# A change to a kernel

A Trainium2 kernel in raw Bass. Each change is traced through the code before it is run; then its result is given, and at the end why.

## The inputs

From the reference program:

~~~python
D_MODEL = 1024
BATCH = 1
SEQ = 1024
DEPTH = 1
D_MIX = D_MODEL
A_HEADS = 8
A_HEAD_DIM = 64
D_A = A_HEADS * A_HEAD_DIM
B_GROUPS = 8
B_GROUP_DIM = 64
D_B = B_GROUPS * B_GROUP_DIM
D_IN = 2 * D_A + D_B
CHUNK = 128
N_EXPERTS = 64
TOP_K = 8
N_EXPERT_GROUPS = 8
TOPK_GROUPS = 4
D_EXPERT = 256
D_SHARED = 256
ROUTED_SCALE = 2.5
EXPERT_BLOCK = 128
EPS = 1e-6
kernel_name = "hybrid_sgu_fnet_moe_encoder"
_drawn_inputs = setup_inputs
def setup_inputs(seed: int = 0) -> dict:
    key = jax.random.key(seed)
    ks = jax.random.split(key, 22)
    f32 = jnp.float32
    L = DEPTH
    def nrm(k, shape, scale):
        return jax.random.normal(k, shape, f32) * scale
    return {
        "x": jax.random.normal(ks[0], (BATCH, SEQ, D_MODEL), f32),
        "norm1_g": 1.0 + nrm(ks[1], (L, D_MODEL), 0.01),
        "w_in": nrm(ks[2], (L, D_MODEL, D_IN), D_MODEL ** -0.5),
        "sgu_ln_g": 1.0 + nrm(ks[3], (L, D_A), 0.01),
        "sgu_ln_b": nrm(ks[4], (L, D_A), 0.02),
        "w_spatial": nrm(ks[5], (L, A_HEADS, CHUNK, CHUNK), CHUNK ** -0.5),
        "b_spatial": 1.0 + nrm(ks[6], (L, A_HEADS, CHUNK), 0.01),
        "out_norm_a_g": 1.0 + nrm(ks[7], (L, D_A), 0.01),
        "out_norm_b_g": 1.0 + nrm(ks[8], (L, D_B), 0.01),
        "w_out": nrm(ks[9], (L, D_MIX, D_MODEL), D_MIX ** -0.5),
        "norm2_g": 1.0 + nrm(ks[10], (L, D_MODEL), 0.01),
        "w_router": nrm(ks[11], (L, D_MODEL, N_EXPERTS), D_MODEL ** -0.5),
        "router_bias": nrm(ks[12], (L, N_EXPERTS), 0.01),
        "w_gate": nrm(ks[13], (L, N_EXPERTS, D_MODEL, D_EXPERT), D_MODEL ** -0.5),
        "w_up": nrm(ks[14], (L, N_EXPERTS, D_MODEL, D_EXPERT), D_MODEL ** -0.5),
        "w_down": nrm(ks[15], (L, N_EXPERTS, D_EXPERT, D_MODEL), D_EXPERT ** -0.5),
        "ws_gate": nrm(ks[16], (L, D_MODEL, D_SHARED), D_MODEL ** -0.5),
        "ws_up": nrm(ks[17], (L, D_MODEL, D_SHARED), D_MODEL ** -0.5),
        "ws_down": nrm(ks[18], (L, D_SHARED, D_MODEL), D_SHARED ** -0.5),
        "final_norm_g": 1.0 + nrm(ks[19], (D_MODEL,), 0.01),
    }
def setup_inputs(seed=0):
    import zlib
    import numpy as np
    out = dict(_drawn_inputs(seed))
    spreads = {}
    factors = {}
    for name, (base, spread) in spreads.items():
        noise = np.random.default_rng([zlib.crc32(name.encode()), seed]).standard_normal(out[name].shape)
        drawn = base * np.exp(spread * noise) if base else spread * noise
        out[name] = __import__('jax').numpy.asarray(drawn.astype(out[name].dtype))
    for name, factor in factors.items():
        out[name] = (out[name] * factor).astype(out[name].dtype)
    return out
~~~

## The kernel

This version passes the check below. Parts that the changes do not touch are left out, as marked.

~~~python
from contextlib import ExitStack
import concourse.bass as bass
from concourse import mybir
P = 128
D = 1024
S = 1024
NC = S // P
KD = D // P
DA = 512
NH = 8
HD = DA // NH
NE = 64
TOPK = 8
NG = 8
GE = NE // NG
TOPG = 4
F = 256
KF = F // P
RSCALE = 2.5
EPS = 1e-6
MAXCH = S // P
NITEM = (S * TOPK) // P + NE
TAB = NITEM + 8
GATED = D + NE
ROWS = S + P
FAR = 2048
BIG = 3.0e38
TURN = 3
GU_PARTS = 2
ALU = mybir.AluOpType
ACT = mybir.ActivationFunctionType
AX = mybir.AxisListType
# ... lines 33 to 39 left out
def build(nc, x, g1, w_in, ln_g, ln_b, wsT, bsT, ga, gb, w_out, g2, w_router, rbias, wg, wu, wd,
          sg, su, sd, dft_pos, dft_ch, gf, out, hn_d, y_d):
    ctx = ExitStack()
    with ctx:
        top = [nc.sbuf_base]
        def place(name, shape, dt, at=None):
            size = 2 if dt in (BF16, F16) else 4
            n = size
            for s in shape[1:]:
                n *= s
            n = (n + 31) // 32 * 32
            if at is None:
                at = top[0]
                top[0] += n
            return nc.alloc_sbuf_tensor_at(name, shape, dt, offset=at)
        base0 = top[0] = (top[0] + 63) // 64 * 64
        KB = 1024
        X_AT = base0
        T_AT = X_AT + 32 * KB
        W_AT = T_AT + 32 * KB
        U_AT = W_AT + 48 * KB
        V_AT = U_AT + 16 * KB
        Z_AT = V_AT + 16 * KB
        S_AT = Z_AT + 16 * KB
        D_AT = S_AT + 8 * KB
        R_AT = D_AT + 8 * KB
        top[0] = R_AT + 12 * KB
        xh = place("xh", [P, NC, D], F32, X_AT)
        T = place("T", [P, KD, S], F32, T_AT)
# ... lines 69 to 79 left out
        U = place("U", [P, 8, 4, P], F32, W_AT + 32 * KB)
# ... lines 81 to 88 left out
        V = place("V", [P, 2, 4, 2, P], F32, S_AT)
# ... lines 90 to 103 left out
        raw_gu = place("raw_gu", [P, 2, 2, KD, F], F32, U_AT)
        raw_dn = place("raw_dn", [P, 2, KF, D], F32, Z_AT)
        w_gu = place("w_gu", [P, 2, 2, 2, KD, F], F32R, X_AT)
        w_dn = place("w_dn", [P, 2, 2, KF, D], F32R, W_AT)
        s_tmp = place("s_tmp", [P, 2, 512], F32, W_AT + 24 * KB)
        Xg = place("Xg", [P, TURN, GATED], F32, W_AT + 32 * KB)
        xTh = place("xTh", [P, KD, P], F32R, R_AT)
        ob = place("ob", [P, TURN, D], F32, S_AT)
        xTl = place("xTl", [P, KD, P], F32R, R_AT + 4 * KB)
        g2_row = place("g2_row", [P, D], F32)
        idx_all = place("idx_all", [P, TAB], I32, top[0] - 4 * KB)
        row_all = place("row_all", [P, TAB], I32, top[0] - 3 * KB)
        le = place("le", [P, 4, NE], F32, top[0] - 2 * KB)
        dch = place("dch", [P, 3, 2, P], F32)
        C_AT = top[0] - 3 * KB
# ... lines 119 to 121 left out
        hh = place("hh", [P, F], F32, C_AT + KB)
        hTh = place("hTh", [P, KF, P], F32R, C_AT + 2 * KB)
        wsp = place("wsp", [P, NH, P], F32)
        M_AT = top[0] - 4 * KB
# ... lines 126 to 139 left out
        wr_sb = place("wr_sb", [P, KD, NE], F32)
        hTl = place("hTl", [P, KF, P], F32R, top[0] - 2 * KB)
        rb_row = place("rb_row", [P, NE], F32)
        tri = place("tri", [P, P], BF16)
        triI = place("triI", [NE, NE], BF16)
        ones = place("ones", [P, P], BF16)
        ms = place("ms", [P, 5, NC], F32)
        rs = place("rs", [P, 5, NC], F32)
        bst = place("bst", [P, NC, 6], F32)
        bag = place("bag", [P, NC, 2], F32)
        vr = place("vr", [P, NC], F32)
        gidxf = place("gidxf", [P, NC, TOPG], F32)
        gi = place("gi", [P, NG], F32)
        gm = place("gm", [P, NC, NG], F32)
        gsum = place("gsum", [P, NC], F32)
        grec = place("grec", [P, NC], F32)
        pidx = place("pidx", [P, 1], F32)
        dump = place("dump", [P, 1], F32)
        nch = place("nch", [NE, 1 + MAXCH], F32)
        nchb = place("nchb", [NE, P], BF16)
        cols = place("cols", [P, 12], F32)
        tab = place("tab", [2, TAB], I32)
        ends = place("ends", [1, 8], I32)
        mhalf = place("mhalf", [P, 1], F32)
        gate = place("gate", [P, TURN], F32)
        zero = place("zero", [P, P], F32)
        idxg = place("idxg", [P, TURN], I32)
        idxs = place("idxs", [P, TURN], I32)
        assert top[0] <= nc.sbuf_usable_end, (top[0], nc.sbuf_usable_end)
        gf_row = place("gf_row", [P, D], F32, R_AT + 8 * KB)
        ya_in = place("ya_in", [P, NC, D], F32, U_AT)
        onehot = place("onehot", [P, TURN, S], F32R, Z_AT)
        ob_high = place("ob_high", [P, TURN, D], F32R, X_AT)
        ob_rest = [place("ob_rest0", [P, D], F32R, Z_AT + 12 * KB), place("ob_rest1", [P, D], F32R, S_AT + 12 * KB),
                   place("ob_rest2", [P, D], F32R, T_AT)]
        tok_row = place("tok_row", [P, S], F16, M_AT + KB)
        slot_col = place("slot_col", [P, TURN], F32, M_AT)
        ps = [ctx.enter_context(nc.psum_tensor(f"ps{i}", [P, 512], F32)) for i in range(6)]
        ps_out = ctx.enter_context(nc.psum_tensor("ps_out", [P, 1024], F32))
        ps += [ps_out[:, 0:512], ps_out[:, 512:1024]]
        def sem(name):
            return ctx.enter_context(nc.semaphore(name))
        s_x = [sem(f"rows_in{c}") for c in range(NC)]
        s_wi = [sem(f"w_in_uv_in{k}") for k in range(KD)]
        s_g1, s_wib, s_small, s_dft = sem("g1_in"), sem("w_in_b_in"), sem("small_in"), sem("dft_in")
        s_wo_in, s_sh_in, s_sd_in, s_gf = sem("w_out_in"), sem("shared_in"), sem("shared_down_in"), sem("gf_in")
        s_lr, s_eps = sem("v_rstd"), sem("eps_added")
        s_cst, s_mk, s_info = sem("consts_ready"), sem("const_made"), sem("table_rows")
        s_sq, s_r1, s_xs, s_t1, s_t1a, s_t1d = (sem(n) for n in (
            "sq1", "rstd1", "xn_rows", "xn_tr", "xn_evac_act", "xn_evac_dve"))
        s_za, s_ge, s_ln, s_vp, s_zb, s_ze = (sem(n) for n in (
            "za_done", "gelu_done", "ln_step", "v_ready", "zb_done", "zT_ready"))
        s_wih, s_wil, s_xth, s_xtl = (sem(n) for n in ("w_in_high", "w_in_rest", "xT_high", "xT_rest"))
        s_sg, s_ya, s_sqa, s_ra, s_yn, s_ta, s_tae = (sem(n) for n in (
            "sgu_done", "ya_ready", "sqa", "rstda", "ya_normed", "ya_tr", "ya_evac"))
        s_bf, s_v, s_va, s_vd, s_y, s_sqb, s_rb, s_yb, s_tb, s_tbe = (sem(n) for n in (
            "butterfly", "V_done", "V_evac_act", "V_evac_dve", "Y_done", "sqb", "rstdb", "yb_ready", "yb_tr",
            "yb_evac"))
        s_wo, s_hx, s_sq2, s_r2, s_hn, s_t3, s_t3a, s_t3d, s_rt, s_sc = (sem(n) for n in (
            "w_out_done", "h_ready", "sq2", "rstd2", "hn_rows", "hn_tr", "hn_evac_act", "hn_evac_dve", "router_done",
            "scores_ready"))
        s_woh, s_wol, s_ch, s_cl = (sem(n) for n in ("w_out_high", "w_out_rest", "cat_high", "cat_rest"))
# ... lines 202 to 209 left out
        s_pick, s_table, s_idx, s_gt, s_gi = (sem(n) for n in (
            "pick_ready", "table_chunk_done", "index_tables", "gate_kept", "gather_column"))
        s_ga = [sem(f"rows_gathered{u}") for u in range(TURN)]
        s_tr, s_xa, s_xd, s_gu, s_si, s_h, s_ht, s_he = (sem(n) for n in (
            "x_tr", "xT_act", "xT_dve", "gate_up", "silu", "h_rows", "h_tr", "hT_ready"))
        s_dn, s_oa, s_turn = sem("down_done"), sem("out_act"), sem("pool_turn")
        s_add = [sem(f"rows_added{u}") for u in range(TURN)]
        s_gu_in = [sem(f"gate_up_in{i}") for i in range(2)]
        s_dn_in = [sem(f"down_in{i}") for i in range(2)]
        s_rg, s_rd, s_turn_sp = sem("gate_up_landed"), sem("down_landed"), sem("sp_turn")
        s_hg, s_lg, s_hd, s_ld, s_hl = (sem(n) for n in ("gu_high", "gu_rest", "down_high", "down_rest", "hT_rest"))
        s_yl = [sem(f"y_last_in{c}") for c in range(NC)]
        s_oh, s_obh, s_obl = sem("onehot_ready"), sem("last_results_high"), sem("last_results_rest")
        s_tok, s_col = sem("token_row"), sem("last_slot_columns")
        s_lastmm, s_sum = sem("last_rows_done"), sem("last_rows_added")
        s_sqf, s_rf, s_of, s_ost = sem("sqf"), sem("rstdf"), sem("out_rows"), sem("out_stored")
# ... lines 226 to 234 left out
        def load_gu(eng, e, at):
            eng.dma_start(raw_gu[:, at, 0, :, :], wg[e].rearrange("(p k) f -> p k f", k=KD)).then_inc(s_gu_in[at], 16)
            eng.dma_start(raw_gu[:, at, 1, :, :], wu[e].rearrange("(p k) f -> p k f", k=KD)).then_inc(s_gu_in[at], 16)
        def load_dn(eng, e, at):
            eng.dma_start(raw_dn[:, at, :, :], wd[e].rearrange("(k p) d -> p k d", p=P)).then_inc(s_dn_in[at], 16)
        def gu_part(t, at, m):
            return t[:, bass.ds(at, 1), m, :, :].rearrange("p a k f -> p (a k) f")
        def turns(eng):
            return eng.value_load(ends[0:1, 0:1], min_val=NE // TURN, max_val=(NITEM + 1) // TURN)
        def last_turn(eng):
            return eng.value_load(ends[0:1, 1:2], min_val=NE // TURN - 1, max_val=(NITEM + 1) // TURN - 1)
        def last_item(eng):
            return eng.value_load(ends[0:1, 2:3], min_val=NE - 1, max_val=NITEM)
        def turns_less(eng, column, less):
            return eng.value_load(ends[0:1, column:column + 1], min_val=NE // TURN - less, max_val=(NITEM + 1) // TURN - less)
        def look(eng, row, i, top_val):
            return eng.value_load(tab[row:row + 1, bass.ds(i, 1)], min_val=0, max_val=top_val)
        def place_of(eng, e):
            return eng.snap((e + 1) % 2, min_val=0, max_val=1)
        block = ctx.enter_context(nc.Block())
        @block.sync
        def _(sp):
# ... lines 257 to 262 left out
            def next_x(c):
                sp.wait_ge(s_xs, c - 1)
                sp.dma_start(x_ring[:, c % 2, :], x_v[c]).then_inc(s_x[c], 16)
# ... lines 266 to 278 left out
            sp.wait_ge(s_cst, 1)
            sp.dma_start(dump_flat, zero[:, None, :].to_broadcast([P, KD, P])).then_inc(s_dz, 16)
            sp.dma_start(y2_flat, zero[:, None, :].to_broadcast([P, (ROWS // P) * KD, P])).then_inc(s_zst, 16)
            sp.wait_ge(s_za, 2 * NC)
            for c in range(NC):
# ... lines 284 to 302 left out
            sp.wait_ge(s_gu_in[1], 32)
            sp.sem_inc(s_rg, 1)
            def load_next_gu(e, at):
                sp.wait_ge(s_hg, (e - 1) * GU_PARTS)
                sp.sem_inc(s_turn_sp, 1)
                sp.wait_ge(s_lg, (e - 1) * GU_PARTS)
                sp.sem_inc(s_turn_sp, 1)
                load_gu(sp, e, at)
            def load_next_dn(e, at):
                sp.wait_ge(s_hd, (e - 1) * KF)
                sp.sem_inc(s_turn_sp, 1)
                sp.wait_ge(s_ld, (e - 1) * KF)
                sp.sem_inc(s_turn_sp, 1)
                load_dn(sp, e, at)
            def gu_landed(at, fills):
                sp.wait_ge(s_gu_in[at], fills * 32)
                sp.sem_inc(s_rg, 1)
            def dn_landed(at, fills):
                sp.wait_ge(s_dn_in[at], fills * 16)
                sp.sem_inc(s_rd, 1)
            gu_landed(0, 1)
            dn_landed(1, 1)
            def store_y0(c):
                sp.wait_ge(s_y0, c + 1)
                sp.dma_start(yv[c], xh[:, c, :]).then_inc(s_yst[c // 4], 16)
            store_y0(0)
            store_y0(1)
            load_next_gu(2, 1)
            for c in range(2, NC):
                store_y0(c)
            sp.wait_ge(s_idx, 2)
            sp.dma_start(gf_row[:, :], spread(gf, D)).then_inc(s_gf, 16)
            with sp.Fori(1, NE // 2 - 1) as t:
                load_next_gu(t * 2 + 1, 0)
                gu_landed(1, t + 1)
                load_next_dn(t * 2, 1)
                dn_landed(0, t)
                load_next_gu(t * 2 + 2, 1)
                gu_landed(0, t + 1)
                load_next_dn(t * 2 + 1, 0)
                dn_landed(1, t + 1)
            load_next_gu(NE - 1, 0)
            gu_landed(1, NE // 2)
            load_next_dn(NE - 2, 1)
            dn_landed(0, NE // 2 - 1)
            gu_landed(0, NE // 2)
            load_next_dn(NE - 1, 0)
            dn_landed(1, NE // 2)
            dn_landed(0, NE // 2)
            sp.wait_ge(s_hg, NE * GU_PARTS)
            sp.sem_inc(s_turn_sp, 1)
            sp.wait_ge(s_lg, NE * GU_PARTS)
            sp.sem_inc(s_turn_sp, 1)
            sp.wait_ge(s_hd, NE * KF)
            sp.sem_inc(s_turn_sp, 1)
            sp.wait_ge(s_ld, NE * KF)
            sp.sem_inc(s_turn_sp, 1)
            before_last = last_turn(sp)
            for u in range(TURN):
                sp.wait_ge(s_add[u], before_last * 16)
                sp.sem_inc(s_turn_sp, 1)
            for c in range(NC):
                sp.dma_start(ya_in[:, c, :], yv[c]).then_inc(s_x[c], 16)
            for c in range(NC):
                sp.wait_ge(s_of, c + 1)
                sp.dma_start(out_v[c], ya_in[:, c, :]).then_inc(s_ost, 16)
            sp.wait_ge(s_ost, 16 * NC)
        @block.tensor
        def _(pe):
            def turn_rows(src, banks, count=KD):
                for k in range(count):
                    last = pe.transpose(ps[banks[k // 4]][:, (k % 4) * P:(k % 4 + 1) * P], src[:, k:D:KD], ident[:, :])
                return last
            def turn_x(c):
                pe.wait_ge(s_xs, c + 1)
                if c >= 2:
                    pe.wait_ge(s_t1a, c - 1)
                    pe.wait_ge(s_t1d, c - 1)
                turn_rows(rows[:, c % 2, :], (0, 1) if c % 2 == 0 else (6, 7)).then_inc(s_t1, 1)
            def z_a_products(c, half, k):
                cols_ = slice(half * DA, (half + 1) * DA)
                high, rest = w_in_high[:, k, cols_], w_in_rest[:, k, cols_]
                for n, (x_, w_) in enumerate(((xt_high, high), (xt_high, rest), (xt_rest, high))):
                    mm = pe.matmul(ps[2 + 2 * (c % 2) + half][:, :], x_[:, c % 2, k, :], w_,
                                   start=(k == 0 and n == 0), stop=(k == KD - 1 and n == 2))
                return mm
            def z_a(c):
# ... lines 390 to 408 left out
            def z_b(g):
                th, et = g // 4, g % 4
                if g == 0:
                    pe.wait_ge(s_wib, 16)
                if g < 4:
                    pe.wait_ge(s_ge, 2 * (NC - 2) + g + 1)
                else:
                    pe.wait_ge(s_ze, g - 3)
                for k in range(KD):
                    mm = pe.matmul(ps[2 + g % 4][:, :], w_in_sb[:, k, 2 * DA + et * P:2 * DA + (et + 1) * P],
                                   T[:, k, th * 512:(th + 1) * 512], start=(k == 0), stop=(k == KD - 1))
                mm.then_inc(s_zb, 1)
# ... lines 421 to 462 left out
            def posn(s0):
                pe.wait_ge(s_va, s0 + 1)
                pe.wait_ge(s_vd, s0 + 1)
                if s0 < 2:
                    pe.wait_ge(s_tae, NC)
                else:
                    pe.wait_ge(s_yb, s0 - 1)
                for ri in range(2):
                    mm = pe.matmul(ps[s0 % 2][:, :], dpos[:, ri, s0, :], V[:, s0 % 2, :, ri, :],
                                   start=(ri == 0), stop=(ri == 1))
                mm.then_inc(s_y, 1)
            def turn_b(s0):
                pe.wait_ge(s_yb, s0 + 1)
                if s0 >= 2:
                    pe.wait_ge(s_tbe, s0 - 1)
                for k in range(4):
                    tr = pe.transpose(ps[6 + s0 % 2][:, k * P:(k + 1) * P], yb[:, s0, k * P:(k + 1) * P], ident[:, :])
                tr.then_inc(s_tb, 1)
# ... lines 481 to 505 left out
            def turn_hn(c):
                pe.wait_ge(s_hn, c + 1)
                if c >= 1:
                    pe.wait_ge(s_t3a, c)
                    pe.wait_ge(s_t3d, c)
                turn_rows(rows[:, c % 2, :], (4, 5)).then_inc(s_t3, 1)
            def router(c):
                pe.wait_ge(s_t3a, c + 1)
                pe.wait_ge(s_t3d, c + 1)
                if c >= 2:
                    pe.wait_ge(s_sc, c - 1)
                for k in range(KD):
                    mm = pe.matmul(ps[6 + c % 2][:, 0:NE], T[:, k, c * P:(c + 1) * P], wr_sb[:, k, :],
                                   start=(k == 0), stop=(k == KD - 1))
                mm.then_inc(s_rt, 1)
# ... lines 521 to 527 left out
            def s_gate_up(q, j):
                th, ft = q // 2, q % 2
                if q >= 2 and j == 0:
                    pe.wait_ge(s_hm, q - 1)
                for k in range(KD):
                    mm = pe.matmul(ps[2 * (q % 2) + j][:, :], sgu_w[:, j, k, ft * P:(ft + 1) * P],
                                   T[:, k, th * 512:(th + 1) * 512], start=(k == 0), stop=(k == KD - 1))
                if j == 1:
                    mm.then_inc(s_q, 1)
            def s_down(c):
                if c >= 2:
                    pe.wait_ge(s_y0, c - 1)
                for half, bank in enumerate(((0, 4), (6, 7))[c % 2]):
                    for k in range(KF):
                        mm = pe.matmul(ps[bank][:, :], hsT[:, k, c * P:(c + 1) * P],
                                       sd_w[:, k, half * 512:(half + 1) * 512], start=(k == 0), stop=(k == KF - 1))
                mm.then_inc(s_sdn, 1)
            def table(c):
                pe.wait_ge(s_pick, c + 1)
                for k in range(TOPK):
                    mm = pe.matmul(ps[5][:, 0:TAB], pick[:, c % 2, k, :], mark[:, c % 2, k, :],
                                   start=(c == 0 and k == 0), stop=(c == NC - 1 and k == TOPK - 1))
                mm.then_inc(s_table, 1)
# ... lines 551 to 584 left out
            def turn_item(u, fills):
                pe.wait_ge(s_ga[u], 16 * fills)
                turn_rows(Xg[:, u, :], (1, 2)).then_inc(s_tr, 1)
            def gate_up(i, e, at):
                pe.wait_ge(s_hg, (e + 1) * GU_PARTS)
                pe.wait_ge(s_lg, (e + 1) * GU_PARTS)
                pe.wait_ge(s_xd, 2 * i + 2)
                for k in range(KD):
                    for x_, part in ((xTh, 0), (xTh, 1), (xTl, 0)):
                        mm = pe.matmul(ps[3][:, :], x_[:, k, :], w_gu[:, bass.ds(at, 1), part, :, k, :],
                                       start=(k == 0 and part == 0 and x_ is xTh), stop=(k == KD - 1 and x_ is xTl))
                mm.then_inc(s_gu, 1)
            def down(i, e, at, first=False):
                pe.wait_ge(s_hd, (e + 1) * 2)
                pe.wait_ge(s_ld, (e + 1) * 2)
                pe.wait_ge(s_hl, i + 1)
                if not first:
                    pe.wait_ge(s_oa, i)
                for half in range(2):
                    for k in range(KF):
                        for h_, part in ((hTh, 0), (hTh, 1), (hTl, 0)):
                            mm = pe.matmul(ps[6 + half][:, :], h_[:, k, :],
                                           w_dn[:, bass.ds(at, 1), part, k, half * 512:(half + 1) * 512],
                                           start=(k == 0 and part == 0 and h_ is hTh), stop=(k == KF - 1 and h_ is hTl))
                mm.then_inc(s_dn, 1)
            def turn_h(i):
                pe.wait_ge(s_h, i + 1)
                for k in range(KF):
                    tr = pe.transpose(ps[5][:, k * P:(k + 1) * P], hh[:, k * P:(k + 1) * P], ident[:, :])
                tr.then_inc(s_ht, 1)
            def expert(i):
                e = look(pe, 0, i, NE - 1)
                return e, place_of(pe, e)
            def item(i, u, turn, now, before, last_one=False):
                if not last_one:
                    turn_item((u + 1) % TURN, turn + 1 if u + 1 < TURN else turn + 2)
                if before:
                    down(i - 1, *before, first=isinstance(i, int) and i == 1)
                after_this = expert(i + 1)
                turn_h(i)
                if not last_one:
                    gate_up(i + 1, *after_this)
                return after_this
            def turn_of_items(turn, before, final=False):
                now = expert(turn * TURN)
                for u in range(TURN):
                    now, before = item(turn * TURN + u, u, turn, now, before, final and u == TURN - 1), now
                return before
            def last_rows(c, items):
                banks = ((0, 1), (2, 3), (4, 5))[c % 3]
                for half, bank in enumerate(banks):
                    for u in items:
                        for part, ob_ in enumerate((ob_high[:, u, :], ob_rest[u])):
                            mm = pe.matmul(ps[bank][:, :], onehot[:, u, c * P:(c + 1) * P],
                                           ob_[:, half * 512:(half + 1) * 512], start=(u == 0 and part == 0),
                                           stop=(u == TURN - 1 and part == 1))
                if TURN - 1 in items:
                    mm.then_inc(s_lastmm, 1)
            pe.wait_ge(s_sd_in, 16)
            pe.wait_ge(s_tab, 1)
            pe.wait_ge(s_hm, 4)
            for c in range(4):
                s_down(c)
            turn_item(0, 1)
            for c in range(4, NC):
                s_down(c)
            gate_up(0, *expert(0))
            pe.wait_ge(s_y0, NC)
            turn_of_items(0, None)
            last = last_item(pe)
            with pe.Fori(1, last_turn(pe)) as t:
                turn_of_items(t, expert(t * TURN - 1))
            two_less = turns_less(pe, 4, 2)
            turn_of_items(two_less + 1, expert(two_less * TURN + (TURN - 1)), final=True)
            down(last, *expert(last))
            pe.wait_ge(s_oh, TURN)
            pe.wait_ge(s_obh, TURN - 1)
            pe.wait_ge(s_obl, TURN - 1)
            for c in range(3):
                last_rows(c, range(TURN - 1))
            pe.wait_ge(s_obh, TURN)
            pe.wait_ge(s_obl, TURN)
            for c in range(3):
                last_rows(c, (TURN - 1,))
# ... lines 669 to 672 left out
        def _(act):
            def square(src, scale, norm, c, done):
                act.activation(junk[:, 0:src.shape[-1]], src, ACT.Square, scale=scale,
                               accum_out=ms[:, norm, c:c + 1]).then_inc(done, 1)
            def sq1(c):
                act.wait_ge(s_x[c], 16)
                if c:
                    act.wait_ge(s_sq, c)
                square(x_ring[:, c % 2, :], D ** -0.5, 0, c, s_sq)
            def evac_x(c):
                act.wait_ge(s_t1, c + 1)
                act.activation(T[:, 0:4, c * P:(c + 1) * P], ps[0 if c % 2 == 0 else 6][:, :].rearrange(
                    "p (k t) -> p k t", k=4), ACT.Copy).then_inc(s_t1a, 1)
            def gelu(c):
                for half, dst in enumerate((u_sb, v_sb)):
                    act.wait_ge(s_za, 2 * c + half + 1)
                    act.activation(dst[:, c, :], ps[2 + 2 * (c % 2) + half][:, :], ACT.Gelu).then_inc(s_ge, 1)
            def split_x(c):
                act.wait_ge(s_t1a, c + 1)
                act.wait_ge(s_t1d, c + 1)
                if c >= 2:
                    act.wait_ge(s_za, 2 * (c - 1))
                act.activation(xt_high[:, c % 2, :, :], T[:, :, c * P:(c + 1) * P], ACT.Copy).then_inc(s_xth, 1)
# ... lines 696 to 709 left out
            def evac_z(g):
                act.wait_ge(s_zb, g + 1)
                act.activation(zT[:, g % 4, (g // 4) * 512:(g // 4 + 1) * 512], ps[2 + g % 4][:, :],
                               ACT.Copy).then_inc(s_ze, 1)
# ... lines 714 to 752 left out
            def split_cat(c):
                if c < 2:
                    act.wait_ge(s_tae, NC)
                    act.wait_ge(s_tbe, NC)
                else:
                    act.wait_ge(s_wo, c - 1)
                act.activation(cat_high[:, c % 2, :, :], T[:, :, c * P:(c + 1) * P], ACT.Copy).then_inc(s_ch, 1)
# ... lines 760 to 783 left out
            def split_gu(at, parts):
                for m in parts:
                    act.activation(gu_part(w_gu[:, :, 0, :, :, :], at, m), gu_part(raw_gu, at, m), ACT.Copy).then_inc(s_hg, 1)
            def split_dn(at):
                for k in range(KF):
                    act.activation(w_dn[:, bass.ds(at, 1), 0, k, :], raw_dn[:, bass.ds(at, 1), k, :],
                                   ACT.Copy).then_inc(s_hd, 1)
            def silu(i):
                act.wait_ge(s_gu, i + 1)
                after(act, s_h, i)
                act.activation(hs[:, :], ps[3][:, 0:F], ACT.Silu).then_inc(s_si, 1)
            def evac_xT(i):
                act.wait_ge(s_tr, i + 1)
                for half in range(2):
                    act.activation(xTh[:, half * 4:half * 4 + 4, :], ps[1 + half][:, :].rearrange(
                        "p (k t) -> p k t", k=4), ACT.Copy).then_inc(s_xa, 1)
            def evac_out(i, u, turn):
                act.wait_ge(s_dn, i + 1)
                after(act, s_add[u], 16 * turn)
                act.activation(ob[:, u, :], ps_out[:, :], ACT.Copy).then_inc(s_oa, 1)
            def evac_h(i):
                act.wait_ge(s_ht, i + 1)
                act.activation(hTh[:, :, :], ps[5][:, 0:KF * P].rearrange("p (k t) -> p k t", k=KF),
                               ACT.Copy).then_inc(s_he, 1)
            def expert(i):
                both = look(act, 1, i, 2 * NE - 1)
                e = act.snap(both // 2, min_val=0, max_val=NE - 1)
                return act.snap(both % 2, min_val=0, max_val=1), e, place_of(act, e)
            def item(i, u, turn, coming, final=False):
                silu(i)
                if final:
                    if u + 1 < TURN:
                        evac_xT(i + 1)
                    evac_h(i)
                    evac_out(i - 1, (u - 1) % TURN, turn if u else turn - 1)
                    if u + 1 < TURN:
                        with act.If(coming[0] > 0):
                            act.wait_ge(s_rd, coming[1] + 1)
                            split_dn(coming[2])
                    return coming
                ahead = expert(i + 2)
                evac_xT(i + 1)
                if isinstance(i, int) and i == 0:
                    act.wait_ge(s_yst[0], 16 * 4)
                with act.If(ahead[0] > 0):
                    act.wait_ge(s_rg, ahead[1] + 1)
                    split_gu(ahead[2], (0,))
                evac_h(i)
                if not (isinstance(i, int) and i == 0):
                    evac_out(i - 1, (u - 1) % TURN, turn if u else turn - 1)
                with act.If(ahead[0] > 0):
                    split_gu(ahead[2], (1,))
                with act.If(coming[0] > 0):
                    act.wait_ge(s_rd, coming[1] + 1)
                    split_dn(coming[2])
                return ahead
            def turn_of_items(turn, final=False):
                coming = expert(turn * TURN + 1)
                for u in range(TURN):
                    coming = item(turn * TURN + u, u, turn, coming, final and u > 0)
# ... lines 844 to 865 left out
            for c in range(NC):
                act.wait_ge(s_sum, c + 1)
                act.wait_ge(s_sq2, NC) if c == 0 else act.wait_ge(s_sqf, c)
                square(ya_in[:, c, :], D ** -0.5, 4, c, s_sqf)
        @block.vector
        def _(dv):
            def norm_x(c):
                dv.wait_ge(s_r1, c + 1)
                if c >= 2:
                    dv.wait_ge(s_t1, c - 1)
                if c == 0:
                    dv.wait_ge(s_g1, 16)
                dv.scalar_tensor_tensor(out=rows[:, c % 2, :], in0=x_ring[:, c % 2, :], scalar=rs[:, 0, c:c + 1],
                                        in1=g1_row[:, :], op0=ALU.mult, op1=ALU.mult).then_inc(s_xs, 1)
            def evac_x(c):
                dv.wait_ge(s_t1, c + 1)
                dv.tensor_copy(T[:, 4:8, c * P:(c + 1) * P], ps[1 if c % 2 == 0 else 7][:, :].rearrange(
                    "p (k t) -> p k t", k=4)).then_inc(s_t1d, 1)
            def norm_v(c):
                dv.wait_ge(s_ge, 2 * c + 2)
                dv.bn_stats(bst[:, c, :], v_sb[:, c, :]).then_inc(s_ln, 1)
                dv.wait_ge(s_ln, 3 * c + 1)
                dv.bn_aggr(bag[:, c, :], bst[:, c, :]).then_inc(s_ln, 1)
                dv.wait_ge(s_lr, c + 1)
                dv.tensor_scalar(v_sb[:, c, :], v_sb[:, c, :], bag[:, c, 0:1], vr[:, c:c + 1], ALU.subtract,
                                 ALU.mult).then_inc(s_ln, 1)
            def rest_x(c):
                dv.wait_ge(s_xth, c + 1)
                if c >= 2:
                    dv.wait_ge(s_za, 2 * (c - 1))
                dv.tensor_tensor(xt_rest[:, c % 2, :, :], T[:, :, c * P:(c + 1) * P],
                                 xt_high[:, c % 2, :, :].bitcast(F32), ALU.subtract).then_inc(s_xtl, 1)
# ... lines 898 to 925 left out
            def fly(*instructions):
                for ins in instructions:
                    steps[0] += 1
                    ins.then_inc(s_bf, 1)
                dv.wait_ge(s_bf, steps[0])
# ... lines 931 to 964 left out
            def rest_cat(c):
                dv.wait_ge(s_ch, c + 1)
                if c >= 2:
                    dv.wait_ge(s_wo, c - 1)
                dv.tensor_tensor(cat_rest[:, c % 2, :, :], T[:, :, c * P:(c + 1) * P],
                                 cat_high[:, c % 2, :, :].bitcast(F32), ALU.subtract).then_inc(s_cl, 1)
            count = [0]
            def step(ins):
                count[0] += 1
                ins.then_inc(s_rv, 1)
                dv.wait_ge(s_rv, count[0])
            def many(instructions):
                for ins in instructions:
                    count[0] += 1
                    ins.then_inc(s_rv, 1)
                dv.wait_ge(s_rv, count[0])
            def shared_h(q):
                dv.wait_ge(s_ssi, q + 1)
                dv.tensor_tensor(hsT[:, q % 2, (q // 2) * 512:(q // 2 + 1) * 512], s_tmp[:, q % 2, :],
                                 ps[2 * (q % 2) + 1][:, :], ALU.mult).then_inc(s_hm, 1)
            def rest_gu(at, e, parts):
                for m in parts:
                    dv.wait_ge(s_hg, e * GU_PARTS + m + 1)
                    dv.tensor_tensor(gu_part(w_gu[:, :, 1, :, :, :], at, m), gu_part(raw_gu, at, m),
                                     gu_part(w_gu[:, :, 0, :, :, :], at, m).bitcast(F32), ALU.subtract).then_inc(s_lg, 1)
            def rest_dn(at, e):
                for k in range(KF):
                    dv.wait_ge(s_hd, e * KF + k + 1)
                    dv.tensor_tensor(w_dn[:, bass.ds(at, 1), 1, k, :], raw_dn[:, bass.ds(at, 1), k, :],
                                     w_dn[:, bass.ds(at, 1), 0, k, :].bitcast(F32), ALU.subtract).then_inc(s_ld, 1)
            wide = [P, NC, NE]
            def route(c):
# ... lines 997 to 1058 left out
            step(dv.tensor_copy(le[:, 2, :], ps[6][:, 0:NE]))
            step(dv.tensor_scalar(le[:, 0, :], le[:, 2, :], pidx[:, 0:1], None, ALU.is_le))
            step(dv.tensor_tensor(le[:, 1, :], le[:, 0, :], le[:, 2, :], ALU.mult))
            step(dv.tensor_reduce(cols[:, 2:3], le[:, 0, :], AX.X, ALU.add))
            step(dv.tensor_reduce(cols[:, 3:4], le[:, 1, :], AX.X, ALU.max))
            step(dv.tensor_scalar(cols[:, 0:1], cols[:, 2:3], float(NE - 1), None, ALU.min))
            step(dv.tensor_scalar(cols[:, 4:5], cols[:, 3:4], pidx[:, 0:1], None, ALU.is_equal))
            step(dv.tensor_scalar(cols[:, 5:6], cols[:, 2:3], float(NE), None, ALU.is_lt))
            step(dv.tensor_tensor(cols[:, 6:7], cols[:, 4:5], cols[:, 5:6], ALU.mult))
            step(dv.tensor_tensor(cols[:, 7:8], cols[:, 0:1], cols[:, 0:1], ALU.add))
            step(dv.tensor_tensor(cols[:, 1:2], cols[:, 7:8], cols[:, 6:7], ALU.add))
            dv.sem_inc(s_cols, 1)
            step(dv.tensor_scalar(ends[0:1, 0:1], ps[6][0:1, NE - 1:NE], 1.0, 1.0 / TURN, ALU.add, ALU.mult))
            many((dv.tensor_scalar(ends[0:1, 1:2], ends[0:1, 0:1], 1.0, None, ALU.subtract),
                  dv.tensor_scalar(ends[0:1, 2:3], ends[0:1, 0:1], float(TURN), 1.0, ALU.mult, ALU.subtract),
                  dv.tensor_scalar(ends[0:1, 4:5], ends[0:1, 0:1], 2.0, None, ALU.subtract)))
            many((dv.memset(le[:, 3, 0:1], 0.0),
                  dv.tensor_scalar(le[:, 3, 1:NE], le[:, 2, 0:NE - 1], float(P), None, ALU.mult)))
            step(dv.scalar_tensor_tensor(out=rt_b[:, :, :], in0=ps[4][:, :].rearrange("p (c e) -> p c e", c=NC),
                                         scalar=1.0, in1=le[:, 3:4, :].to_broadcast(wide), op0=ALU.add, op1=ALU.add))
# ... lines 1079 to 1087 left out
            def slot_marks(c):
                if c >= 2:
                    dv.wait_ge(s_table, c - 1)
                marks = [dv.tensor_scalar(mark[:, c % 2, k, :], count_row[:, :], item8[:, c, k:k + 1], token[:, c:c + 1],
                                          ALU.is_equal, ALU.mult) for k in range(TOPK)]
                picks = [dv.tensor_scalar(pick[:, c % 2, k, :], count_row[:, 1:P + 1], place8[:, c, k:k + 1], None,
                                          ALU.is_equal) for k in range(TOPK)]
                many(marks + picks)
                dv.sem_inc(s_pick, 1)
            slot_marks(0)
            slot_marks(1)
            shared_h(1)
            for c in range(2, NC):
                slot_marks(c)
                if c == 5:
                    shared_h(2)
            dv.wait_ge(s_table, NC)
            dv.tensor_scalar(idx_all[:, :], ps[5][:, 0:TAB], float(FAR), dump[:, 0:1], ALU.add, ALU.min).then_inc(s_idx, 1)
            dv.wait_ge(s_idx, 1)
            dv.tensor_tensor(row_all[:, :], idx_all[:, :], copy_row[:, :], ALU.add).then_inc(s_idx, 1)
            shared_h(3)
            def gated_h(i, u):
                dv.wait_ge(s_si, i + 1)
                dv.wait_ge(s_gt, i + 1)
                after(dv, s_ht, i)
                dv.scalar_tensor_tensor(out=hh[:, :], in0=hs[:, :], scalar=gate[:, u:u + 1],
                                        in1=ps[3][:, F:2 * F], op0=ALU.mult, op1=ALU.mult).then_inc(s_h, 1)
            def rest_xT(i):
                for half in range(2):
                    dv.wait_ge(s_xa, 2 * i + half + 1)
                    part = slice(half * 4, half * 4 + 4)
                    dv.tensor_tensor(xTl[:, part, :], ps[1 + half][:, :].rearrange("p (k t) -> p k t", k=4),
                                     xTh[:, part, :].bitcast(F32), ALU.subtract).then_inc(s_xd, 1)
            def rest_h(i):
                dv.wait_ge(s_he, i + 1)
                dv.tensor_tensor(hTl[:, :, :], ps[5][:, 0:KF * P].rearrange("p (k t) -> p k t", k=KF),
                                 hTh[:, :, :].bitcast(F32), ALU.subtract).then_inc(s_hl, 1)
            def expert(i):
                both = look(dv, 1, i, 2 * NE - 1)
                e = dv.snap(both // 2, min_val=0, max_val=NE - 1)
                return dv.snap(both % 2, min_val=0, max_val=1), e, place_of(dv, e)
            def item(i, u, coming, final=False):
                gated_h(i, u)
                if final:
                    if u + 1 < TURN:
                        rest_xT(i + 1)
                    rest_h(i)
                    if u + 1 < TURN:
                        with dv.If(coming[0] > 0):
                            rest_dn(coming[2], coming[1])
                    return coming
                ahead = expert(i + 2)
                rest_xT(i + 1)
                if isinstance(i, int) and i == 0:
                    dv.wait_ge(s_yst[1], 16 * 4)
                with dv.If(ahead[0] > 0):
                    rest_gu(ahead[2], ahead[1], (0,))
                rest_h(i)
                with dv.If(ahead[0] > 0):
                    rest_gu(ahead[2], ahead[1], (1,))
                with dv.If(coming[0] > 0):
                    rest_dn(coming[2], coming[1])
                return ahead
            def turn_of_items(turn, final=False):
                coming = expert(turn * TURN + 1)
                for u in range(TURN):
                    coming = item(turn * TURN + u, u, coming, final and u > 0)
            def y0(c):
                dv.wait_ge(s_sdn, c + 1)
                for half, bank in enumerate(((0, 4), (6, 7))[c % 2]):
                    piece = xh[:, c, half * 512:(half + 1) * 512]
                    ins = dv.tensor_tensor(piece, ps[bank][:, :], piece, ALU.add)
                ins.then_inc(s_y0, 1)
            dv.wait_ge(s_tab, 1)
            second = expert(1)
            for c in range(NC):
                y0(c)
                if c < GU_PARTS:
                    rest_gu(1, 0, (c,))
                if c == 5:
                    rest_xT(0)
            rest_dn(1, 0)
            with dv.If(second[0] > 0):
                dv.wait_ge(s_yst[1], 16 * 4)
                rest_gu(second[2], second[1], range(GU_PARTS))
            turn_of_items(0)
            with dv.Fori(1, last_turn(dv)) as t:
                turn_of_items(t)
            two_less = turns_less(dv, 4, 2)
            turn_of_items(two_less + 1, final=True)
            for u in range(TURN - 1):
                dv.wait_ge(s_obh, u + 1)
                dv.tensor_tensor(ob_rest[u][:, :], ob[:, u, :], ob_high[:, u, :].bitcast(F32), ALU.subtract).then_inc(s_obl, 1)
            dv.wait_ge(s_obh, TURN)
            dv.tensor_tensor(ob_rest[TURN - 1][:, :], ps_out[:, :], ob_high[:, TURN - 1, :].bitcast(F32),
                             ALU.subtract).then_inc(s_obl, 1)
            def add_last(c):
                dv.wait_ge(s_yl[c], 16)
                dv.wait_ge(s_lastmm, c + 1)
                for half, bank in enumerate(((0, 1), (2, 3), (4, 5))[c % 3]):
                    piece = ya_in[:, c, half * 512:(half + 1) * 512]
                    ins = dv.tensor_tensor(piece, ps[bank][:, :], piece, ALU.add)
                ins.then_inc(s_sum, 1)
            add_last(0)
# ... lines 1192 to 1200 left out
        def _(gp):
            made = [0]
            def make(ins):
                made[0] += 1
                ins.then_inc(s_mk, 1)
# ... lines 1206 to 1226 left out
            def inverse_root(dst, src, done):
                roots[0] += 1
                gp.tensor_scalar(dst, src, EPS, None, ALU.add).then_inc(s_eps, 1)
                gp.wait_ge(s_eps, roots[0])
                gp.tensor_tensor(dst, dst, mhalf[:, :], ALU.pow).then_inc(done, 1)
            def rstd(norm, c, squares, done):
                gp.wait_ge(squares, c + 1)
                inverse_root(rs[:, norm, c:c + 1], ms[:, norm, c:c + 1], done)
# ... lines 1235 to 1265 left out
            def gather(i, u):
                gp.tensor_copy(idxg[:, u:u + 1], idx_all[:, bass.ds(i, 1)]).then_inc(s_gi, 1)
                gp.wait_ge(s_gi, i + 1)
                gp.sem_inc(s_turn, 1)
                gp.indirect_dma_start(out=Xg[:, u, :], out_offset=None, in_=hn_d[:, :],
                                      in_offset=bass.IndirectOffsetOnAxis(ap=idxg[:, u:u + 1], axis=0),
                                      bounds_check=top_row, oob_is_err=False).then_inc(s_ga[u], 16)
            def keep_gate(i, u):
                e = look(gp, 0, i, NE - 1)
                gp.wait_ge(s_tr, i + 1)
                after(gp, s_h, i - 2)
                gp.sem_inc(s_turn, 1)
                gp.tensor_copy(gate[:, u:u + 1], Xg[:, u, bass.ds(e + D, 1)]).then_inc(s_gt, 1)
                gp.wait_ge(s_gt, i + 1)
            def add_rows(i, u, turn):
                after(gp, s_add[u], 16 * turn)
                gp.sem_inc(s_turn, 1)
                gp.tensor_copy(idxs[:, u:u + 1], row_all[:, bass.ds(i, 1)]).then_inc(s_sc_col, 1)
                gp.wait_ge(s_sc_col, i + 1)
                gp.sem_inc(s_turn, 1)
                gp.wait_ge(s_oa, i + 1)
                if u < 2:
                    after(gp, s_add[u + 1], 16 * turn)
                else:
                    gp.wait_ge(s_add[0], 16 * turn + 16)
                gp.sem_inc(s_turn, 1)
                gp.indirect_dma_start(out=y_d[:, :], out_offset=bass.IndirectOffsetOnAxis(ap=idxs[:, u:u + 1], axis=0),
                                      in_=ob[:, u, :], in_offset=None, compute_op=ALU.add,
                                      bounds_check=top_dump).then_inc(s_add[u], 16)
            def item(i, u, turn):
                keep_gate(i + 1, (u + 1) % TURN)
                gather(i + 1 + TURN, (u + 1) % TURN)
                if not (isinstance(i, int) and i == 0):
                    add_rows(i - 1, (u - 1) % TURN, turn if u else turn - 1)
            def turn_of_items(turn):
                for u in range(TURN):
                    item(turn * TURN + u, u, turn)
            gp.wait_ge(s_hst[0], 16 * 4)
            gp.wait_ge(s_hst[1], 16 * 4)
            gp.wait_ge(s_gst, 16)
            gp.wait_ge(s_tab, 1)
            gp.wait_ge(s_q, 4)
            gp.wait_ge(s_idx, 2)
            gp.wait_ge(s_dz, 16)
            for i in range(TURN):
                gather(i, i)
            keep_gate(0, 0)
            gather(TURN, 0)
            gp.iota(tok_row[:, :], pattern=[[1, S]], base=0, channel_multiplier=0,
                    allow_small_or_imprecise_dtypes=True).then_inc(s_tok, 1)
            gp.wait_ge(s_zst, 16)
            gp.wait_ge(s_yst[0], 16 * 4)
            gp.wait_ge(s_yst[1], 16 * 4)
            turn_of_items(0)
            with gp.Fori(1, last_turn(gp)) as t:
                turn_of_items(t)
            two_less = turns_less(gp, 4, 2)
            first = (two_less + 1) * TURN
            keep_gate(first + 1, 1)
            add_rows(two_less * TURN + (TURN - 1), TURN - 1, two_less)
            keep_gate(first + 2, 2)
            for u in range(TURN):
                gp.tensor_copy(slot_col[:, u:u + 1], idx_all[:, bass.ds(first + u, 1)]).then_inc(s_col, 1)
            gp.wait_ge(s_col, TURN)
            gp.wait_ge(s_hd, NE * KF)
            gp.sem_inc(s_turn, 1)
            gp.wait_ge(s_ld, NE * KF)
            gp.sem_inc(s_turn, 1)
            gp.wait_ge(s_tok, 1)
            for u in range(TURN):
                gp.tensor_scalar(onehot[:, u, :], tok_row[:, :], slot_col[:, u:u + 1], None, ALU.is_equal).then_inc(s_oh, 1)
            for c in range(NC):
                gp.wait_ge(s_x[c], 48)
                if c == 0:
                    for u in range(TURN):
                        n = last_turn(gp)
                        gp.wait_ge(s_add[u], n * 16)
                        gp.sem_inc(s_turn, 1)
                gp.dma_start(ya_in[:, c, :], yv2[c], accum_op=ALU.add).then_inc(s_yl[c], 16)
            for c in range(NC):
                rstd(4, c, s_sqf, s_rf)
BUTTERFLY = 24
def after(eng, semaphore, value):
    if not isinstance(value, int) or value > 0:
        eng.wait_ge(semaphore, value)
_INS = ["x", "norm1_g", "w_in", "sgu_ln_g", "sgu_ln_b", "w_spatial", "b_spatial", "out_norm_a_g", "out_norm_b_g",
        "w_out", "norm2_g", "w_router", "router_bias", "w_gate", "w_up", "w_down", "ws_gate", "ws_up", "ws_down"]
def dft_tables():
    import numpy as np
    q = np.arange(P)[:, None, None]
    s = NC * np.arange(P)[None, None, :] + np.arange(NC)[None, :, None]
    th = 2 * np.pi * ((q * s) % S) / S
    pos = np.stack([np.cos(th), np.sin(th)], axis=1) / 256.0
    k = np.arange(64)
    th = 2 * np.pi * (np.outer(k, k) % 64) / 64
    C = np.kron(np.eye(2), np.cos(th))
    Sn = np.kron(np.eye(2), np.sin(th))
    ch = np.stack([np.stack([C, -Sn], 1), np.stack([Sn, C], 1), np.stack([-Sn, -C], 1)], 1)
    return pos.astype(np.float32), ch.astype(np.float32)
def kernel(**inputs):
    import numpy as np
    import concourse.bacc as bacc
    from concourse.bass_utils import run_bass_kernel_spmd as run
    nc = bacc.Bacc("TRN2", target_bir_lowering=False, num_devices=1)
    a = {k: np.asarray(inputs[k])[0] for k in _INS}
    a["final_norm_g"] = np.asarray(inputs["final_norm_g"])
# ... lines 1372 to 1376 left out
    h = {k: nc.dram_tensor("in_" + k, a[k].shape, F32, kind="ExternalInput").ap() for k in order}
    out = nc.dram_tensor("result", (S, D), F32, kind="ExternalOutput").ap()
    hn_d = nc.dram_tensor("hn_rows_dram", (S, GATED), F32, kind="Internal").ap()
    y_d = nc.dram_tensor("y_rows_dram", (2 * ROWS, D), F32, kind="Internal").ap()
# ... lines 1381 to 1387 left out
~~~

## The check

Each version is built for the chip and then run in the instruction-level simulator with its race detector on. The run must end, and the outputs must be finite and agree with the reference within bounds. A version can fail by a data race, a semaphore race, a deadlock, NaN or inf, wrong values, a read of memory that it has not written, or a refusal by the build. The simulator fills memory that was never written with NaN and refuses most reads of bytes that still belong to an earlier tile. The race detector takes semaphore waits and drains, with what follows from them, as order. Queue order serves between TensorE's matmuls and transposes, except in the row-tile case below; on another engine it does not order a compute instruction's write after an earlier compute instruction's read, whatever the distance. It also counts as data races, when nothing orders them, two engines on one PSUM bank and 32-partition quadrant, reads included; two matmuls from different row tiles of one tiling mode into one bank and quadrant; and two Pool instructions in which different Q7 cores both read or both write the same 16 partitions, the cores being counted from each operand's start partition. A wait on an engine's compute instruction covers its earlier compute instructions. Most reads of SBUF or PSUM bytes last written under another tensor's name are refused, padding included.

## Change 1, to the kernel above

~~~diff
--- before.py
+++ after.py
@@ -168,7 +168,7 @@
         assert top[0] <= nc.sbuf_usable_end, (top[0], nc.sbuf_usable_end)
         gf_row = place("gf_row", [P, D], F32, R_AT + 8 * KB)
         ya_in = place("ya_in", [P, NC, D], F32, U_AT)
-        onehot = place("onehot", [P, TURN, S], F32R, Z_AT)
+        onehot = [place(f"onehot{u}", [P, S], F32R, W_AT + 32 * KB + u * GATED * 4) for u in range(TURN)]
         ob_high = place("ob_high", [P, TURN, D], F32R, X_AT)
         ob_rest = [place("ob_rest0", [P, D], F32R, Z_AT + 12 * KB), place("ob_rest1", [P, D], F32R, S_AT + 12 * KB),
                    place("ob_rest2", [P, D], F32R, T_AT)]
@@ -352,10 +352,6 @@
             sp.wait_ge(s_hg, NE * GU_PARTS)
             sp.sem_inc(s_turn_sp, 1)
             sp.wait_ge(s_lg, NE * GU_PARTS)
-            sp.sem_inc(s_turn_sp, 1)
-            sp.wait_ge(s_hd, NE * KF)
-            sp.sem_inc(s_turn_sp, 1)
-            sp.wait_ge(s_ld, NE * KF)
             sp.sem_inc(s_turn_sp, 1)
             before_last = last_turn(sp)
             for u in range(TURN):
@@ -635,7 +631,7 @@
                 for half, bank in enumerate(banks):
                     for u in items:
                         for part, ob_ in enumerate((ob_high[:, u, :], ob_rest[u])):
-                            mm = pe.matmul(ps[bank][:, :], onehot[:, u, c * P:(c + 1) * P],
+                            mm = pe.matmul(ps[bank][:, :], onehot[u][:, c * P:(c + 1) * P],
                                            ob_[:, half * 512:(half + 1) * 512], start=(u == 0 and part == 0),
                                            stop=(u == TURN - 1 and part == 1))
                 if TURN - 1 in items:
@@ -1126,11 +1122,13 @@
                 both = look(dv, 1, i, 2 * NE - 1)
                 e = dv.snap(both // 2, min_val=0, max_val=NE - 1)
                 return dv.snap(both % 2, min_val=0, max_val=1), e, place_of(dv, e)
-            def item(i, u, coming, final=False):
+            def item(i, u, now, coming, final=False):
                 gated_h(i, u)
                 if final:
                     if u + 1 < TURN:
                         rest_xT(i + 1)
+                        with dv.If(now[0] > 0):
+                            rest_dn(now[2], now[1])
                     rest_h(i)
                     if u + 1 < TURN:
                         with dv.If(coming[0] > 0):
@@ -1140,18 +1138,17 @@
                 rest_xT(i + 1)
                 if isinstance(i, int) and i == 0:
                     dv.wait_ge(s_yst[1], 16 * 4)
+                else:
+                    with dv.If(now[0] > 0):
+                        rest_dn(now[2], now[1])
                 with dv.If(ahead[0] > 0):
-                    rest_gu(ahead[2], ahead[1], (0,))
+                    rest_gu(ahead[2], ahead[1], range(GU_PARTS))
                 rest_h(i)
-                with dv.If(ahead[0] > 0):
-                    rest_gu(ahead[2], ahead[1], (1,))
-                with dv.If(coming[0] > 0):
-                    rest_dn(coming[2], coming[1])
                 return ahead
             def turn_of_items(turn, final=False):
-                coming = expert(turn * TURN + 1)
+                now, coming = expert(turn * TURN), expert(turn * TURN + 1)
                 for u in range(TURN):
-                    coming = item(turn * TURN + u, u, coming, final and u > 0)
+                    now, coming = coming, item(turn * TURN + u, u, now, coming, final and u > 0)
             def y0(c):
                 dv.wait_ge(s_sdn, c + 1)
                 for half, bank in enumerate(((0, 4), (6, 7))[c % 2]):
@@ -1321,19 +1318,19 @@
                 turn_of_items(t)
             two_less = turns_less(gp, 4, 2)
             first = (two_less + 1) * TURN
+            gp.wait_ge(s_tok, 1)
+            def rows_of(u):
+                gp.tensor_copy(slot_col[:, u:u + 1], idx_all[:, bass.ds(first + u, 1)]).then_inc(s_col, 1)
+                gp.wait_ge(s_col, u + 1)
+                gp.tensor_scalar(onehot[u][:, :], tok_row[:, :], slot_col[:, u:u + 1], None, ALU.is_equal).then_inc(s_oh, 1)
             keep_gate(first + 1, 1)
             add_rows(two_less * TURN + (TURN - 1), TURN - 1, two_less)
+            gathers = turns(gp)
+            gp.wait_ge(s_ga[0], gathers * 16 + 16)
+            rows_of(0)
+            rows_of(1)
             keep_gate(first + 2, 2)
-            for u in range(TURN):
-                gp.tensor_copy(slot_col[:, u:u + 1], idx_all[:, bass.ds(first + u, 1)]).then_inc(s_col, 1)
-            gp.wait_ge(s_col, TURN)
-            gp.wait_ge(s_hd, NE * KF)
-            gp.sem_inc(s_turn, 1)
-            gp.wait_ge(s_ld, NE * KF)
-            gp.sem_inc(s_turn, 1)
-            gp.wait_ge(s_tok, 1)
-            for u in range(TURN):
-                gp.tensor_scalar(onehot[:, u, :], tok_row[:, :], slot_col[:, u:u + 1], None, ALU.is_equal).then_inc(s_oh, 1)
+            rows_of(2)
             for c in range(NC):
                 gp.wait_ge(s_x[c], 48)
                 if c == 0:
~~~

### Trace

1. The hunks in order.
   - Placement: `onehot` becomes three F32R tensors `[P, S]` at `W_AT + 32 KB + u*4352`. It was one tensor at `Z_AT`.
   - SP tail: the waits on `s_hd` and `s_ld` at `NE * KF` go, ahead of the `ya_in` loads.
   - PE `last_rows`: the index becomes `onehot[u][:, c*P:...]`.
   - DVE `item`: a new argument `now`. `rest_dn` runs for item i's own expert before `rest_h(i)`. Both `rest_gu` parts run before `rest_h(i)`.
   - DVE `turn_of_items`: a `now, coming` pair is carried.
   - Pool tail: `rows_of(u)` per slot, a wait on `s_ga[0]`, and the `s_hd`/`s_ld` waits removed.

2. Bytes of the new `onehot`. `Xg` starts at `W_AT + 32 KB`, with rows of GATED*4 = 1088*4 = 4352 bytes, 13056 in all. Each `onehot[u]` covers 4096 of the 4352 bytes of `Xg[:, u, :]`, columns 0 to 1023, and leaves gate columns 1024 to 1087. `w_dn` is 2*2*2*1024*4 = 32 KB from `W_AT` and ends where `Xg` begins. The region end, 32768+13056 = 45824, is below 48 KB. No top-of-memory growth follows.

3. Is any gather into slot 0 still in flight at `rows_of(0)`? Let T be `ends[0]`. The Pool loop runs turns 1 to T-2. Item i gathers i+4, so item 3T-4 issues `gather(3T, 0)`, one past the last item. Slot 0 has then received items 0, 3, ..., 3T: T+1 gathers, 16T+16 counts. The wait `gathers * 16 + 16`, with `gathers = turns(gp)` = T, is exactly that full count. The Trainium skill states that only the full count of 16 per DMA means all data landed. The previous slot 0 fill was consumed before this gather was issued, because `keep_gate(3T-3, 0)` waits `s_tr` at 3T-2, so fills do not overlap on the semaphore.

4. Are slots 1 and 2 free? `first` = 3(T-1). The gathers of item first+1 and first+2 are the last into those slots. `keep_gate(first + 1, 1)` waits `s_tr` >= first+2, so PE has waited for that gather and finished its transposes; `rows_of(1)` follows. `keep_gate(first + 2, 2)` waits `s_tr` >= first+3, then `rows_of(2)`. Slot 0's transposes ended before `gather(3T, 0)`. In the final turn PE calls `turn_item` only for slots 1 and 2 (`last_one` skips the third), so nothing reads `Xg[0]` again.

5. Does the gate read meet bytes renamed by `onehot`? `keep_gate(first+2, 2)` reads `Xg[:, 2, 1024+e]` before `rows_of(2)`, and outside its 4096 bytes anyway. `keep_gate` also ends on `s_gt`, so its own reads are finished.

6. `rows_of` operands. `tensor_copy` writes `slot_col[:, u]`, the wait `s_col` >= u+1 orders the scalar read on the same engine, and `tok_row` is covered by the moved `s_tok` wait. All operands start at partition 0, so every Q7 core keeps its own partitions. All 4096 bytes of each `onehot[u]` are written under that name, and PE waits `s_oh` >= TURN before reading. The slice remains a [128, 128] F32R stationary operand.

7. Can Pool stall here? `keep_gate(first+2)` needs the transpose that PE issues at the start of item first+1, whose own needs do not include `s_oh`. `add_rows` for item 3T-4 is still issued before `rows_of`. SP's `s_add` waits are thus still met.

8. SP's removed waits. `ya_in` is 32 KB at `U_AT`, the bytes of `raw_gu` (2*2*8*256*4 = 32 KB). `raw_dn` is 16 KB at `Z_AT`, outside it. The remaining `s_hg` and `s_lg` waits at `NE * GU_PARTS` cover both readers of `raw_gu`. The y rows are still guarded by `s_add[u]` at (T-1)*16.

9. What else sits on `raw_dn`? `ob_rest0` at `Z_AT + 12 KB` is `raw_dn[1, 1]`, used by even experts, the last being 62. Expert 63 owns at least one later item, so 62 starts at first+1 at the latest. The DVE write waits `s_obh` >= 1. The ACT lines producing it are left out (844 to 865). The printed `evac_out(first+1)` in ACT's last item waits `s_dn`, and that down waited `s_ld` for its expert. If `ob_high` comes after the turn on ACT, the order closes; the removed waits were on SP and Pool and did not precede this write.

10. DVE trips, one item per expert. Item 0: expert 0's `rest_dn(1, 0)` ran in the prologue, so the `else` skips it. Item 1: `now` = `expert(1)`, `rest_dn` of expert 1 waits `s_hd` 3 and 4 from ACT's item 0. Item 30: `now` = expert 30, split by ACT in item 29. Final turn: u=0 handles first through the ordinary branch; u=1 does `now` = first+1, and after `rest_h` does `coming` = first+2; u=2 does none. Each flagged expert is handled once, in order, so `s_ld` counts match `e * KF + k + 1`.

11. Does the later `rest_dn` starve anyone? PE `down(i)` runs in PE item i+1, after DVE item i. SP's `load_next_dn(i+1)` waits `s_ld` >= 2i, experts up to i-1, finished in DVE item i-1; `dn_landed(i)` follows and feeds ACT's `split_dn` at the end of its item i-1. DVE reaches `rest_dn(i-1)` needing only ACT item i-2's split and the opening of item i-1. `gu_landed(i+2)` needs `load_next_dn(i+1)` and `s_lg` up to expert i+1, both finished in item i-1. No cycle there.

12. Does `rest_gu` part 1 before `rest_h(i)` close a loop? ACT issues part 1 after `evac_h(i)` and `evac_out(i-1)`. `evac_h(i)` needs PE `turn_h(i)`, hence `gated_h(i)` (already issued) and `down(i-1)`, which needs `s_hl` >= i from `rest_h(i-1)`. `evac_out(i-1)` needs that down and an add from item i-4. None needs `rest_h(i)`.

13. Overwrites by the moved rests. `w_gu` of expert e-2 was last read by `gate_up(i)`, before `silu(i)`, which `gated_h(i)` awaited. For `w_dn`, `rest_dn` waits `s_hd`, and ACT's split came after `evac_out` waited on the earlier down, which itself waited `s_ld`. Raw buffers refill only after `s_hd`/`s_ld` or `s_hg`/`s_lg`. In item 0 the `s_yst[1]` wait still precedes `rest_gu`.

14. Weighing: no fault stands. The riskiest new access is the `onehot[0]` write over `Xg[:, 0]`, into which an extra gather lands; `gp.wait_ge(s_ga[0], gathers * 16 + 16)` closes it. Residual doubt lies in the left-out ACT tail and the extra registers held on DVE. The forecast is a pass.

Verdict before the run: it passes the check (chance of passing: 87 in 100).

### Result

The version passed the check. It also gave the right result on a Trainium2 chip.

## Why change 1 passed

A near version failed with a data race:

~~~text
RaceCondition: Single-core race (core 0)
WRITE(onehot0_151) without proper synchronization with prior op WRITE(Xg_92) that updates rows_gathered0 to 512, but this WRITE only waited on rows_gathered0 >= 496. The prior op is SDMA packets on SWDGE queue 0 (qPoolDynamic) engines 0,1,2,3,4,5,6,7,8,9,10,11,12,13,14,15 (#181 on engine 0).
Prior Instruction I-8381 :  PL DMACopy out=[dt.float32@Xg_92_set:[[3264, 128], [1, 1088]]] in=[dt.float32@hn_rows_dram_set:[[1088, 1024], [1, 1088]], dt.int32@idxg_147_set:[[3, 128], [1, 1]], R[Pool_val_1023_8086]] queue=qPoolDynamic mode=Copy oob_is_err=False cce_op=AluOpType.bypass single_packet=False ant_dge_precooked=False  update:S[rows_gathered0]+=16
[cut]
~~~

From that version to this one:

~~~diff
--- before.py
+++ after.py
@@ -1326,4 +1326,6 @@
             keep_gate(first + 1, 1)
             add_rows(two_less * TURN + (TURN - 1), TURN - 1, two_less)
+            gathers = turns(gp)
+            gp.wait_ge(s_ga[0], gathers * 16 + 16)
             rows_of(0)
             rows_of(1)
~~~

The easiest place to break is slot 0. `onehot[0]` takes the first 4096 of the 4352 bytes that `Xg[:, 0, :]` uses per partition. The Pool loop's last item issues `gather(i + 1 + TURN, (u + 1) % TURN)` into slot 0 for an item one past the end. No `turn_item` waits for that fill.

The near version lacked `gathers = turns(gp)` and `gp.wait_ge(s_ga[0], gathers * 16 + 16)`. Its message names the pair: the DMACopy into `Xg` that brings `rows_gathered0` to 512, and a write of `onehot0` that had waited only for 496. So T = `ends[0]` is 31 there, and slot 0 gets 32 fills. The 496 is 16*31, the value `turn_item` awaits for item 90, likely reaching Pool through `s_tr` in `keep_gate`. The added wait asks for 31*16+16 = 512.

The deciding rule is in the Trainium skill's DMA page: only the full semaphore count means all data landed, and issue order on Pool gives no completion. The race detector applies it. Slots 1 and 2 need no such line, since PE waits for their last gathers and `keep_gate` waits `s_tr`. In the earlier kernel `onehot` lay at `Z_AT`, away from `Xg`, so the spare gather could not meet it.

The trace in hindsight. The forecast was right. Step 3 decided it: it found the gather for item 3T, counted T+1 fills of slot 0, and matched the wait to 16T+16. The near message confirms this with 512 at T = 31. Step 9 rested on the left-out ACT tail for the order of `ob_high`; the pass supports that order. The pass also settles the step 14 doubt over extra registers on DVE.

To carry over. When a buffer is moved onto a prefetch ring, count the fills of each slot, including one issued past the last item that nobody consumes, and check that the new writer waits for the full count of the last fill.
